# A change to a kernel

A Trainium2 kernel in raw Bass. Each change is traced through the code before it is run; then its result is given, and at the end why.

## The inputs

From the reference program:

~~~python
D_MODEL = 1024
BATCH = 1
SEQ = 512
DEPTH = 1
DEC_BATCH = 8
DEC_SEQ = 4
PAST_LEN = 2048
PAGE_SIZE = 128
LRU_WIDTH = D_MODEL // 2
LRU_BLOCKS = 8
LRU_BLOCK_W = LRU_WIDTH // LRU_BLOCKS
CONV_W = 4
RG_C = 8.0
ATTN_WIDTH = D_MODEL - LRU_WIDTH
HEAD_DIM = 64
N_HEADS = ATTN_WIDTH // HEAD_DIM
IDX_HEADS = 8
IDX_DIM = 64
TOPK_MAX = 256
QBLOCK = 128
D_FF = 4 * D_MODEL
ROPE_THETA = 10000.0
EPS = 1e-6
PROJ_SIZES = (LRU_WIDTH, LRU_WIDTH, ATTN_WIDTH, ATTN_WIDTH, ATTN_WIDTH, IDX_HEADS * IDX_DIM, IDX_DIM, IDX_HEADS)
D_IN_PROJ = sum(PROJ_SIZES)
kernel_name = 'hymba_rglru_dsa_step'
_drawn_inputs = setup_inputs
def setup_inputs(seed: int = 0) -> dict:
    key = jax.random.key(seed)
    ks = jax.random.split(key, 24)
    n_pages = PAST_LEN // PAGE_SIZE
    n_pool = (DEC_BATCH * n_pages * 5) // 4
    nrm = lambda k, shape, s: jax.random.normal(k, shape, jnp.float32) * s
    page_table = jax.random.permutation(ks[0], n_pool)[:DEC_BATCH * n_pages].reshape(DEC_BATCH, n_pages).astype(jnp.int32)
    u = jax.random.uniform(ks[1], (DEPTH, LRU_WIDTH), jnp.float32, 0.9, 0.999)
    a0 = u ** (1.0 / RG_C)
    lam = jnp.log(a0 / (1.0 - a0))
    return {
        'x_prompt': nrm(ks[2], (BATCH, SEQ, D_MODEL), 1.0),
        'x_sample': nrm(ks[3], (DEC_BATCH, DEC_SEQ, D_MODEL), 1.0),
        'cache_k': nrm(ks[4], (DEPTH, n_pool, PAGE_SIZE, N_HEADS, HEAD_DIM), 1.0),
        'cache_v': nrm(ks[5], (DEPTH, n_pool, PAGE_SIZE, N_HEADS, HEAD_DIM), 1.0),
        'cache_kidx': nrm(ks[6], (DEPTH, n_pool, PAGE_SIZE, IDX_DIM), 1.0),
        'state_h': nrm(ks[7], (DEPTH, DEC_BATCH, LRU_WIDTH), 0.5),
        'state_conv': nrm(ks[8], (DEPTH, DEC_BATCH, CONV_W - 1, LRU_WIDTH), 1.0),
        'page_table': page_table,
        'g_pre_mix': 1.0 + nrm(ks[9], (DEPTH, D_MODEL), 0.02),
        'w_in': nrm(ks[10], (DEPTH, D_MODEL, D_IN_PROJ), D_MODEL ** -0.5),
        'conv_w': nrm(ks[11], (DEPTH, CONV_W, LRU_WIDTH), CONV_W ** -0.5),
        'conv_b': nrm(ks[12], (DEPTH, LRU_WIDTH), 0.01),
        'w_a': nrm(ks[13], (DEPTH, LRU_BLOCKS, LRU_BLOCK_W, LRU_BLOCK_W), LRU_BLOCK_W ** -0.5),
        'b_a': nrm(ks[14], (DEPTH, LRU_WIDTH), 0.01),
        'w_i': nrm(ks[15], (DEPTH, LRU_BLOCKS, LRU_BLOCK_W, LRU_BLOCK_W), LRU_BLOCK_W ** -0.5),
        'b_i': nrm(ks[16], (DEPTH, LRU_WIDTH), 0.01),
        'lam': lam,
        'w_out': nrm(ks[17], (DEPTH, D_MODEL, D_MODEL), D_MODEL ** -0.5),
        'g_post_mix': 1.0 + nrm(ks[18], (DEPTH, D_MODEL), 0.02),
        'g_pre_ffn': 1.0 + nrm(ks[19], (DEPTH, D_MODEL), 0.02),
        'w_ff1': nrm(ks[20], (DEPTH, D_MODEL, D_FF), D_MODEL ** -0.5),
        'w_ff2': nrm(ks[21], (DEPTH, D_FF, D_MODEL), D_FF ** -0.5),
        'g_post_ffn': 1.0 + nrm(ks[22], (DEPTH, D_MODEL), 0.02),
    }
def setup_inputs(seed=0):
    import zlib
    import numpy as np
    out = dict(_drawn_inputs(seed))
    spreads = {}
    factors = {'b_a': 22.439, 'b_i': 8.0, 'g_post_mix': 10.704, 'g_pre_ffn': 39.181, 'g_post_ffn': 58.803}
    for name, (base, spread) in spreads.items():
        noise = np.random.default_rng([zlib.crc32(name.encode()), seed]).standard_normal(out[name].shape)
        drawn = base * np.exp(spread * noise) if base else spread * noise
        out[name] = __import__('jax').numpy.asarray(drawn.astype(out[name].dtype))
    for name, factor in factors.items():
        out[name] = (out[name] * factor).astype(out[name].dtype)
    return out
~~~

## The kernel

This version passes the check below. Parts that the changes do not touch are left out, as marked.

~~~python
from contextlib import ExitStack
import concourse.bass as bass
from concourse import mybir
P = 128
F32 = mybir.dt.float32
F32R = mybir.dt.float32r
I32 = mybir.dt.int32
ALU = mybir.AluOpType
ACT = mybir.ActivationFunctionType
AX_X = mybir.AxisListType.X
D_MODEL = 1024
SEQ = 512
DEC_BATCH = 8
DEC_SEQ = 4
NS = DEC_BATCH * DEC_SEQ
NT = SEQ + NS
HALF = NT // 2
PAST = 2048
PAGE = 128
NPG = PAST // PAGE
NPOOL = DEC_BATCH * NPG * 5 // 4
WIDTH = 512
CT = WIDTH // P
NH = 8
HD = 64
KT = D_MODEL // P
D_FF = 4 * D_MODEL
FT = D_FF // P
QB = SEQ // P
TOPK_P = min(256, SEQ // 4)
TOPK_S = min(256, (PAST + DEC_SEQ) // 4)
NKEY = PAST + NS
GRP = DEC_BATCH // 4
EPS = 1e-6
POOL_TILES = (2, 5)
POOL_RESTS = (1, 4)
RG_C = 8.0
OUT_OF_REACH = -2.0 ** 100
TAKEN = -3e38
XW = 3 + SEQ + DEC_BATCH * (3 + DEC_SEQ)
SCALE = HD ** -0.5
IDX_SCALE = (HD ** -0.5) * (NH ** -0.5)
G_PRE_MIX, G_POST_MIX, G_PRE_FFN, G_POST_FFN = 0, 8, 16, 24
CONV_W0, CONV_B, B_A, B_I, LAM, H0, CONV0 = 32, 48, 52, 56, 60, 64, 96
NPAR = 192
E_QI, E_KW, E_Q, E_K, E_XL, E_GATE, E_V, E_WO, E_MIX = 0, 8, 10, 18, 26, 34, 42, 47, 63
HT = FT // 2
PIECE = KT * P
PIECES = 2 * (HT + 2 * KT)
SCP_AT = {1: 0, 2: 256, 3: 640}
KSTEPS = GRP * NPG
ATT_UNITS = QB * NH
SCAN_ROUNDS = (15, 22, 29)
def build(nc, xT_d, par_d, w_in_d, w_kw_d, w_out_d, w_mlp_d, wgate_d, ck_d, cv_d, ci_d, steps_d, ptT_d,
          ident_d, rope_d, causal_d, ind_d, newmask_d, keyoff_d, yT_d, kT_d, v_d, kiT_d, lru_d):
    with ExitStack() as ctx:
        def sb(name, shape, dt=F32):
            return ctx.enter_context(nc.sbuf_tensor(name, shape, dt))
        def sem(name):
            return ctx.enter_context(nc.semaphore(name))
        bank = [ctx.enter_context(nc.psum_tensor(f"bank{i}", [P, 512], F32)) for i in range(8)]
        start = {}
        def region(name, shape):
            start[name] = nc.sbuf_base
            return sb(name, shape)
        def over(name, shape, place, offset, dt=F32R):
            return nc.alloc_sbuf_tensor_at(name, shape, dt, offset=start[place] + 4 * offset)
        regX = region("regX", [P, KT * NT])
# ... lines 69 to 71 left out
        wring = region("wring", [P, 2, 4096])
        arena = region("arena", [P, 17872])
        hn_hi = over("hn_hi", [P, KT, NT], "regR", 0)
        hn_lo = over("hn_lo", [P, KT, NT], "regQ", 0)
        h_hi = over("h_hi", [P, HT * NT], "arena", 0)
        h_lo = over("h_lo", [P, HT * NT], "arena", HT * NT)
        w_raw = wring[:, 0, 0:2 * PIECE].rearrange("p (s c) -> p s c", s=2)
        w_hi = over("w_hi", [P, 2, PIECE], "wring", 4096)
        smask = over("smask", [NS, NKEY], "arena", 3 * 2048)
        w_lo = over("w_lo", [P, 2, PIECE], "wring", 4096 + 2 * PIECE)
        lx = sb("lx", [P, 6 * NT])
        scp = sb("scp", [P, 1152])
        qbd = sb("qbd", [P, DEC_BATCH, CT, 32])
        kwrow = sb("kwrow", [P, 5, 72])
        wgate = sb("wgate", [P, 2, CT, P])
        ident = sb("ident", [P, P])
# ... lines 88 to 110 left out
        def tiles(region, n=KT):
            return region[:, 0:n * NT].rearrange("p (k t) -> p k t", t=NT)
# ... lines 113 to 120 left out
        S = regX[:, 0:GRP * NKEY].rearrange("p (g c) -> p g c", g=GRP)
        R = regM[:, 0:GRP * NKEY].rearrange("p (g c) -> p g c", g=GRP)
        work_s = regM[0:NS, 4 * NT:4 * NT + NKEY]
        work_p = regM[:, 4 * NT:4 * NT + 1152]
        pT = regR[:, 0:GRP * 17 * P].rearrange("p (g r c) -> p g r c", g=GRP, r=17)
        at = 0
        def carve(n):
            nonlocal at
            at += n
            return arena[:, at - n:at]
        kv = carve(3 * 2048).rearrange("p (s b c) -> p s b c", s=3, b=4)
        kidx_in_sb = arena[:, 0:4096].rearrange("p (b c) -> p b c", b=4)
        scs = carve(NKEY)[0:NS, :]
        kT = carve(CT * NT).rearrange("p (k t) -> p k t", t=NT)
        v = carve(5 * 512).rearrange("p (j c) -> p j c", j=5)
# ... lines 136 to 154 left out
        wslot = [wring[:, s, :].rearrange("p (k c) -> p k c", k=KT) for s in range(2)]
# ... lines 156 to 160 left out
        w_in = [sem("w_in_even"), sem("w_in_odd")]
        kidx_in = sem("kidx_in")
        q_placed = sem("q_placed")
        kv_in = [sem(f"kv_in{i}") for i in range(3)]
        x_again = sem("x_again")
        stored = sem("stored")
        state_stored = sem("state_stored")
        gemm_mm = sem("gemm_mm")
# ... lines 169 to 196 left out
        kx_tr = sem("kx_tr")
# ... lines 198 to 207 left out
        k_mm = sem("k_mm")
# ... lines 209 to 232 left out
        sm_ev = sem("sm_ev")
        smax_rd = sem("smax_rd")
        se_rd = sem("se_rd")
        st_tr = sem("st_tr")
        st_ev = sem("st_ev")
        v_mm = sem("v_mm")
# ... lines 239 to 262 left out
        N_CONST = 8
        w_src = [w_in_d[i] for i in range(6)] + [w_out_d[i] for i in range(2)]
        @block.sync
        def _(eng):
            for i in range(4):
                c = slice(i * 2 * NT, (i + 1) * 2 * NT)
                eng.dma_start(regX[:, c], xT_d[:, c]).then_inc(x_in[i], 16)
            eng.dma_start(wring[:, 0, :], w_src[0]).then_inc(w_in[0], 16)
            eng.dma_start(steps[:, :], steps_d).then_inc(steps_in, 16)
            eng.dma_start(pt_own[:, :], bass.AP(tensor=ptT_d.tensor, offset=0, ap=[[DEC_BATCH, NPG], [0, 8], [1, DEC_BATCH]])).then_inc(const_in, 16)
            eng.dma_start(keyoff[:, :], keyoff_d).then_inc(const_in, 16)
            eng.dma_start(wkw, w_kw_d).then_inc(kw_in, 16)
            eng.dma_start(lx[:, 4 * NT:6 * NT], rope_d).then_inc(const_in, 16)
            eng.dma_start(ident[:, :], ident_d).then_inc(const_in, 16)
            eng.dma_start(causal[:, :], causal_d).then_inc(const_in, 16)
            eng.dma_start(ind[:, :, :], ind_d).then_inc(const_in, 16)
            eng.dma_start(newmask[:, :], newmask_d).then_inc(const_in, 16)
            eng.dma_start(wgate[:, :, :, :], wgate_d).then_inc(const_in, 16)
            eng.dma_start(wring[:, 1, :], w_src[1]).then_inc(w_in[1], 16)
            page_regs = [eng.alloc_register(f"page{b4}") for b4 in range(4)]
            def stream(s, slot, table, freed, uses):
                eng.load(page_regs, steps[0:1, bass.ds(s * 4, 4)])
                page = [eng.snap(r, min_val=0, max_val=NPOOL - 1) for r in page_regs]
                if freed is not None:
                    eng.wait_ge(freed, uses)
                for b4 in range(4):
                    eng.dma_start(kv[:, slot, b4, :], table[bass.ds(page[b4], 1), :, :].rearrange("a p c -> p (a c)")).then_inc(kv_in[slot], 16)
            eng.wait_ge(steps_in, 16)
            stream(0, 2, ck_d, None, 0)
            stream(1, 0, ck_d, kx_tr, 16)
            stream(2, 1, ck_d, kx_tr, 16)
            with eng.Fori(0, 9) as i:
                for j in range(3):
                    stream(i * 3 + (3 + j), (j + 2) % 3, ck_d, k_mm, i * 3 + (j + 1))
            for s in (30, 31):
                stream(s, (s + 2) % 3, ck_d, k_mm, s - 2)
            for s in range(3):
                stream(s, (s + KSTEPS + 2) % 3, cv_d, k_mm, KSTEPS - 2 + s)
            with eng.Fori(0, 9) as i:
                for j in range(3):
                    stream(i * 3 + (3 + j), (j + KSTEPS + 2) % 3, cv_d, v_mm, i * 3 + (j + 1))
            for s in (30, 31):
                stream(s, (s + KSTEPS + 2) % 3, cv_d, v_mm, s - 2)
            eng.wait_ge(gemm_mm, E_WO + 8)
            for s in range(2):
                eng.dma_start(w_raw[:, s, :], w_mlp_d[s]).then_inc(piece_in[s], 16)
            with eng.Fori(0, PIECES // 2 - 1) as i:
                for s in range(2):
                    eng.wait_ge(w_lo_rd, i * 2 + (s + 1))
                    eng.dma_start(w_raw[:, s, :], w_mlp_d[bass.ds(i * 2 + (2 + s), 1), :, :].rearrange("a p c -> p (a c)")).then_inc(piece_in[s], 16)
            for k in range(KT):
                if k in POOL_TILES:
# ... lines 315 to 322 left out
        def _(eng):
            steps = [0]
            def link(ins):
                steps[0] += 1
                ins.then_inc(pool_step, 1)
                eng.wait_ge(pool_step, steps[0])
            def gather(dst, rows, index, landed):
                eng.indirect_dma_start(dst, None, rows, bass.IndirectOffsetOnAxis(ap=index, axis=0)).then_inc(landed, 16)
            nc.gpsimd.memset(regQ[:, :], 0.0)
            nc.gpsimd.memset(pTp_at[:, 0:512], 0.0)
# ... lines 333 to 337 left out
            def rope(t, out, parts=P):
                r, w = raw[0:parts, t % 2, :], swp[0:parts, t % 2, :]
                eng.wait_ge(gemm_ev, 2 * t + 2)
                nc.gpsimd.tensor_tensor(r, r, cosT[0:parts, :], ALU.mult)
                link(nc.gpsimd.tensor_tensor(w, w, sinT[0:parts, :], ALU.mult))
                nc.gpsimd.tensor_tensor(out, r, w, ALU.add).then_inc(rope_out, 1)
# ... lines 344 to 346 left out
            rope(4, kiT[0:HD, :], HD)
            eng.wait_ge(kx_tr, 8)
            for b in range(4):
                gather(kidx_in_sb[:, b, :], ci_rows, row_i[:, 4 + b:5 + b], kidx_in)
# ... lines 351 to 357 left out
            for c in range(CT):
# ... lines 359 to 378 left out
                nc.gpsimd.tensor_tensor(u0, u0, ga[:, 0:DEC_BATCH], ALU.add).then_inc(u_rd, 1)
            eng.wait_ge(gemm_ev, E_WO)
            eng.dma_start(v_d[0:SEQ, :].rearrange("(j p) c -> p j c", p=P), v[:, 0:4, :]).then_inc(state_stored, 16)
            eng.dma_start(v_d[SEQ:NT, :], v[0:NS, 4, :]).then_inc(state_stored, 16)
# ... lines 383 to 386 left out
                nc.gpsimd.tensor_copy(pack[:, c, 28:36], xl[:, c, SEQ:NT].rearrange("p (b t) -> p b t", t=DEC_SEQ)[:, :, DEC_SEQ - 1]).then_inc(pk_rd, 1)
            eng.wait_ge(pk_rd, 4)
            eng.dma_start(lru_d, pack[:, :, :]).then_inc(state_stored, 16)
            eng.wait_ge(st_tr, 10)
            eng.dma_start(regX[:, :], xT_d).then_inc(x_again, 16)
            for u in range(ATT_UNITS):
                eng.wait_ge(pa_r, u + 1)
                if u >= 4:
                    eng.wait_ge(pa_t, u - 3)
                nc.gpsimd.tensor_scalar(diag[:, u % 4, :], ident[:, :], stat[:, u % 4, 3:4], None, ALU.mult).then_inc(pa_n, 1)
            def residual(k, branch, n):
                eng.wait_ge(rstd_rd, n)
                link(nc.gpsimd.tensor_tensor(branch[:, k, :], branch[:, k, :], rstd, ALU.mult))
                return nc.gpsimd.tensor_tensor(xT[:, k, :], xT[:, k, :], branch[:, k, :], ALU.add)
            eng.wait_ge(x_again, 16)
            for k in POOL_TILES:
                residual(k, oT, 2).then_inc(x1_pool, 1)
# ... lines 404 to 420 left out
        def _(eng):
            steps = [0]
            def link(ins):
                steps[0] += 1
                ins.then_inc(act_step, 1)
                eng.wait_ge(act_step, steps[0])
            def gemm_out(e):
                eng.wait_ge(gemm_mm, e + 1)
                return bank[e % 4]
            eng.dma_start(par[:, :], par_d).then_inc(par_in, 16)
# ... lines 431 to 433 left out
            def root_mean_square(n):
                eng.wait_ge(ssq_mm, n)
                eng.wait_ge(averager_rd, 1)
                for hf in range(2):
                    nc.scalar.activation(rstd[:, hf * HALF:(hf + 1) * HALF], bank[4 + hf][:, 0:HALF], ACT.Sqrt,
                                         bias=eps[:, 0:1]).then_inc(rms_rd, 1)
# ... lines 440 to 458 left out
                        last = nc.scalar.copy(kw[HD:HD + NH, c], src[HD:HD + NH, 0:HALF])
                    last.then_inc(gemm_ev, 1)
            def load_block(n):
                eng.dma_start(wring[:, n % 2, :], w_src[n]).then_inc(w_in[n % 2], 16)
            def place_queries(t, m, compact):
                eng.wait_ge(rope_out, t + 1)
                nc.scalar.copy(qz[0:HD, 2 * m, :], raw[0:HD, t % 2, 0:SEQ])
                nc.scalar.copy(qz[HD:P, 2 * m + 1, :], raw[HD:P, t % 2, 0:SEQ])
                nc.scalar.copy(compact[:, m, :], raw[:, t % 2, SEQ:NT]).then_inc(q_placed, 1)
            eng.wait_ge(zero_rd, 1)
            for t in range(5):
# ... lines 470 to 477 left out
            nc.scalar.copy(kw[0:HD, :], kiT[0:HD, :])
            nc.scalar.copy(kiT[HD:P, :], kiT[0:HD, :]).then_inc(ki_dup, 1)
            eng.wait_ge(q_placed, CT)
            for e in range(2):
# ... lines 482 to 492 left out
            for g in range(GRP):
                for u in range(8):
                    eng.wait_ge(kx_tr, 8 * g + u + 1)
                    if g == 1 and u == 0:
                        eng.wait_ge(kd_mm, 5)
                    nc.scalar.copy(kidxT[:, u // 2, (u % 2) * 512:(u % 2) * 512 + 512], bank[4 + u % 2][:, :]).then_inc(kx_ev, 1)
                for d in range(5):
                    eng.wait_ge(kd_mm, 5 * g + d + 1)
# ... lines 501 to 536 left out
            def lru_gates(c, u):
                gate, hf = u // 2, u % 2
                eng.wait_ge(lg_mm, 4 * c + u + 1)
                bias = par[:, (B_A, B_I)[gate] + c:(B_A, B_I)[gate] + c + 1]
                nc.scalar.activation((ga, gi)[gate][:, hf * HALF:(hf + 1) * HALF], bank[6 + u % 2][:, 0:HALF],
                                     ACT.Sigmoid, bias=bias).then_inc(lg_ev, 1)
            def lru_decay(c):
                if c == 0:
                    eng.wait_ge(sp_rd, 1)
                eng.wait_ge(lg_ev, 4 * c + 4)
                link(nc.scalar.activation(aa, ga, ACT.Exp, scale=sp[:, c:c + 1]))
                nc.scalar.activation(dd, aa, ACT.Square)
                nc.scalar.activation(ga, ga, ACT.Tanh, scale=sp[:, c:c + 1]).then_inc(tanh_rd, 1)
            def lru_root(c):
                eng.wait_ge(dd_rd, c + 1)
                nc.scalar.activation(dd, dd, ACT.Sqrt, scale=-1.0).then_inc(root_rd, 1)
            def unit_end(unit):
                c, stage = unit // 3, unit % 3
                if unit >= 0 and stage == 1:
                    lru_gates(c, 0)
                    lru_gates(c, 1)
                for i in range(2):
                    sample_scores(8 + 2 * unit + i)
                if unit >= 0 and stage == 0:
                    lru_taps(c)
                elif unit >= 0 and stage == 1:
                    lru_gates(c, 2)
                    lru_gates(c, 3)
                    lru_decay(c)
                elif unit >= 0:
                    lru_root(c)
            def sample_scores(s):
                eng.wait_ge(k_mm, s + 1)
                nc.scalar.mul(S[:, s // NPG, (s % NPG) * P:(s % NPG + 1) * P], bank[4 + s % 2][:, 0:P], SCALE).then_inc(k_ev, 1)
            for m in range(CT):
# ... lines 572 to 575 left out
            for m in range(CT):
                for hf in range(2):
                    e = E_XL + 2 * m + hf
                    src = gemm_out(e)
                    if hf == 0:
                        nc.scalar.copy(xl[:, m, 3:3 + HALF], src[:, 0:HALF]).then_inc(gemm_ev, 1)
                    else:
                        n = SEQ - HALF
                        nc.scalar.copy(xl[:, m, 3 + HALF:3 + SEQ], src[:, 0:n])
                        dst = xl[:, m, 3 + SEQ:XW].rearrange("p (b w) -> p b w", w=3 + DEC_SEQ)[:, :, 3:3 + DEC_SEQ]
                        nc.scalar.copy(dst, src[:, n:n + NS].rearrange("p (b t) -> p b t", t=DEC_SEQ)).then_inc(gemm_ev, 1)
                unit_end(m)
            load_block(5)
# ... lines 589 to 592 left out
                        eng.wait_ge(ks_mm, 5)
                    nc.scalar.activation(mixT[:, m, hf * HALF:(hf + 1) * HALF], src[:, 0:HALF], ACT.Gelu_apprx_tanh).then_inc(gemm_ev, 1)
                unit_end(4 + m)
            load_block(6)
            for j in range(5):
                src = gemm_out(E_V + j)
                n = P if j < 4 else NS
                nc.scalar.copy(v[0:n, j, :], src[0:n, :]).then_inc(gemm_ev, 1)
                if j < 4:
                    unit_end(8 + j)
            load_block(7)
            for g in range(GRP):
                eng.wait_ge(kn_mm, g + 1)
                nc.scalar.mul(S[:, g, PAST:NKEY], bank[4 + g][:, 0:NS], SCALE).then_inc(kn_ev, 1)
            for g in range(GRP):
                eng.wait_ge(smax_rd, g + 1)
                nc.scalar.activation(S[:, g, :], S[:, g, :], ACT.Exp, bias=sstat[:, g, 6:7], accum_out=sstat[:, g, 7:8]).then_inc(se_rd, 1)
            for g in range(GRP):
                for q in range(5):
                    n = 5 * g + q
                    eng.wait_ge(st_tr, n + 1)
                    if q < 4:
                        ins = nc.scalar.copy(pT[:, g, 4 * q:4 * q + 4, :], bank[2 + n % 2][:, :].rearrange("p (r c) -> p r c", r=4))
                    else:
                        ins = nc.scalar.copy(pT[0:NS, g, 16, :], bank[2 + n % 2][0:NS, 0:P])
                    ins.then_inc(st_ev, 1)
            def exponentials(u):
                nk = P * (u // NH + 1)
                eng.wait_ge(pa_m, u + 1)
                nc.scalar.activation(probs[u % 4][:, 0:nk], probs[u % 4][:, 0:nk], ACT.Exp, bias=stat[:, u % 4, 1:2],
                                     accum_out=stat[:, u % 4, 2:3]).then_inc(pa_e, 1)
            def transposed_out(u):
                nk = P * (u // NH + 1)
                eng.wait_ge(pa_t, u + 1)
                if u == 0:
                    eng.wait_ge(kd_mm, 10)
                nc.scalar.copy(probsT[u % 4][:, 0:nk], bank[6 + u % 2][:, 0:nk]).then_inc(pa_te, 1)
            for u in range(ATT_UNITS + 2):
                if u < ATT_UNITS:
                    exponentials(u)
                if u >= 2:
                    transposed_out(u - 2)
            for g in range(GRP):
                eng.wait_ge(so_tr, g + 1)
# ... lines 637 to 643 left out
            for m in range(KT):
                for hf in range(2):
# ... lines 646 to 648 left out
                    nc.scalar.activation(sqT[:, m, c], src[:, 0:HALF], ACT.Square).then_inc(gemm_ev, 1)
            def round_piece(n, parity, freed, uses):
                eng.wait_ge(freed, uses)
                eng.wait_ge(piece_in[parity], (n - parity) * 8 + 16)
                nc.scalar.copy(w_hi[:, parity, :], w_raw[:, parity, :]).then_inc(w_hi_rd, 1)
            root_mean_square(2)
            for n in range(2):
# ... lines 656 to 665 left out
            for k in range(KT):
                eng.wait_ge(hn_f, k + 1)
                nc.scalar.copy(hn_hi[:, k, :], normed[:, k % 4, :]).then_inc(hn_hi_rd, 1)
            def rectify(j, parity, wait=True):
                for hf in range(2):
                    u = j * 2 + hf
                    if hf == 0 and wait:
                        eng.wait_ge(h_sq, j - 1)
                    eng.wait_ge(h_mm, u + 1)
                    nc.scalar.activation(relu_t[:, parity, hf * HALF:(hf + 1) * HALF], bank[(2 * parity + hf) % 4][:, 0:HALF], ACT.Relu).then_inc(h_ev, 1)
            def round_hidden(j, half, parity):
                eng.wait_ge(h_sq, j + 1)
                nc.scalar.copy(h_hi[:, bass.ds((j - half * HT) * NT, NT)], square_t[:, parity, :]).then_inc(h_hi_rd, 1)
            def weighted(v, parity, hf):
                eng.wait_ge(f_mm, v + 1)
                return bank[(2 * parity + hf) % 4][:, 0:HALF]
# ... lines 682 to 699 left out
                def output(m, parity, last=False):
                    if half == 0:
                        for hf in range(2):
                            src = weighted(m * 2 + (v0 + hf), parity, hf)
                            nc.scalar.copy(regM[:, bass.ds(m * NT + hf * HALF, HALF)], src).then_inc(f_ev, 1)
                    else:
                        for hf in range(2):
                            eng.wait_ge(f_add, m * 2 + (hf + 1))
                            c = m * NT + hf * HALF
                            nc.scalar.activation(regQ[:, bass.ds(c, HALF)], regM[:, bass.ds(c, HALF)], ACT.Square).then_inc(f_sq, 1)
# ... lines 710 to 725 left out
            def link(ins):
                steps[0] += 1
                ins.then_inc(dve_step, 1)
                eng.wait_ge(dve_step, steps[0])
# ... lines 730 to 734 left out
            def inverse_rms(n):
                for hf in range(2):
                    c = slice(hf * HALF, (hf + 1) * HALF)
                    eng.wait_ge(rms_rd, 2 * n - 1 + hf)
                    ins = vec.reciprocal(rstd[:, c], rstd[:, c])
                ins.then_inc(rstd_rd, 1)
                eng.wait_ge(rstd_rd, n)
# ... lines 742 to 816 left out
            def scan(c):
                eng.wait_ge(u_rd, c + 1)
                vec.tensor_tensor_scan(xl[:, c, 0:NT], aa, gi, 0.0, ALU.mult, ALU.add).then_inc(scan_rd, 1)
# ... lines 820 to 841 left out
            def masked(u):
                n, h = u // NH, u % NH
                nk = P * (n + 1)
                mask = causal[:, :] if n == 0 else scp[:, SCP_AT[n]:SCP_AT[n] + nk]
                eng.wait_ge(pa_s, u + 1)
                if u >= 4:
                    eng.wait_ge(pa_t, u - 3)
                link(vec.tensor_tensor_reduce(out=probs[u % 4][:, 0:nk], in0=bank[4 + u % 2][:, 0:nk], in1=mask, scale=SCALE, scalar=TAKEN,
                                              op0=ALU.add, op1=ALU.max, accum_out=stat[:, u % 4, 0:1]))
                vec.tensor_scalar(stat[:, u % 4, 1:2], stat[:, u % 4, 0:1], -1.0, None, ALU.mult).then_inc(pa_m, 1)
            def row_sum(u):
                eng.wait_ge(pa_e, u + 1)
                vec.reciprocal(stat[:, u % 4, 3:4], stat[:, u % 4, 2:3]).then_inc(pa_r, 1)
            def pair_out(w):
                eng.wait_ge(pa_o, w + 1)
                n, m = w // CT, w % CT
                vec.tensor_copy(mixT[:, 4 + m, n * P:(n + 1) * P], bank[w % 2][:, 0:P]).then_inc(pa_oe, 1)
# ... lines 859 to 877 left out
            def rest_of_piece(n, parity):
                eng.wait_ge(w_hi_rd, n + 1)
                vec.tensor_tensor(w_lo[:, parity, :], w_raw[:, parity, :], w_hi[:, parity, :].bitcast(F32), ALU.subtract).then_inc(w_lo_rd, 1)
# ... lines 881 to 885 left out
            def rest_of_input(k):
                if k not in POOL_RESTS:
                    eng.wait_ge(hn_hi_rd, k + 1)
                    vec.tensor_tensor(hn_lo[:, k, :], normed[:, k % 4, :], hn_hi[:, k, :].bitcast(F32), ALU.subtract).then_inc(hn_lo_rd, 1)
# ... lines 890 to 900 left out
            def rest_of_hidden(j, half, parity):
                at = bass.ds((j - half * HT) * NT, NT)
                eng.wait_ge(h_hi_rd, j + 1)
                vec.tensor_tensor(h_lo[:, at], square_t[:, parity, :], h_hi[:, at].bitcast(F32), ALU.subtract).then_inc(h_lo_rd, 1)
# ... lines 905 to 917 left out
                def add_output(m, parity):
                    if half == 1:
                        for hf in range(2):
                            out = regM[:, bass.ds(m * NT + hf * HALF, HALF)]
                            eng.wait_ge(f_mm, m * 2 + (v0 + hf + 1))
                            vec.tensor_tensor(out, out, bank[(2 * parity + hf) % 4][:, 0:HALF], ALU.add).then_inc(f_add, 1)
# ... lines 924 to 940 left out
        def _(eng):
            pe = nc.tensor
            def mean_square(squares, k):
                for hf in range(2):
                    ins = pe.matmul(bank[4 + hf][:, 0:HALF], averager[:, :], squares[:, k, hf * HALF:(hf + 1) * HALF],
                                    start=(k == 0), stop=(k == KT - 1))
                if k == KT - 1:
                    ins.then_inc(ssq_mm, 1)
            def slot_free(e):
                if e >= 4:
                    eng.wait_ge(gemm_ev, e - 3)
            def product(e, hf, lhs, rhs, parts=P):
                slot_free(e)
                for k in range(KT):
                    ins = pe.matmul(bank[e % 4][0:parts, 0:HALF], lhs(k), rhs[:, k, hf * HALF:(hf + 1) * HALF],
                                    start=(k == 0), stop=(k == KT - 1))
                ins.then_inc(gemm_mm, 1)
            def tile_product(e, w, m, rhs):
                for hf in range(2):
                    product(e + hf, hf, lambda k: w[:, k, m * P:(m + 1) * P], rhs)
            def weights(n):
                eng.wait_ge(w_in[n % 2], 16 * (n // 2 + 1))
                return wslot[n % 2]
            eng.wait_ge(averager_rd, 1)
            for k in range(KT):
                eng.wait_ge((sq_even, sq_odd)[k % 2], k // 2 + 1)
# ... lines 967 to 986 left out
            for u in range(24):
# ... lines 988 to 991 left out
                elif u == 1:
                    eng.wait_ge(wm_rd, 1)
                pe.matmul(bank[6 + u % 2][:, 0:nk], qz[:, h, n * P:(n + 1) * P], kiT[:, 0:nk], start=True, stop=True).then_inc(pi_mm, 1)
            eng.wait_ge(qis_rd, 1)
            for g in range(GRP):
                eng.wait_ge(kidx_in, 64 * (g + 1))
                for u in range(8):
# ... lines 999 to 1001 left out
                    for j in range(4):
                        ins = pe.transpose(bank[4 + u % 2][:, j * P:(j + 1) * P],
                                           kidx_in_sb[:, u // 2, ((u % 2) * 4 + j) * P:((u % 2) * 4 + j + 1) * P], ident[:, :])
                    ins.then_inc(kx_tr, 1)
                eng.wait_ge(kx_ev, 8 * g + 8)
                for d in range(5):
# ... lines 1008 to 1031 left out
            def key_scores(s):
# ... lines 1033 to 1039 left out
                for m in range(CT):
                    for b4 in range(4):
                        ins = pe.matmul(bank[4 + s % 2][32 * b4:32 * b4 + 32, 0:P], qbd[:, 4 * (s // NPG) + b4, m, :],
                                        kv[:, slot, b4, m * P:(m + 1) * P], start=(m == 0), stop=(m == CT - 1))
                ins.then_inc(k_mm, 1)
            def lru_gate(c, u):
                n = 4 * c + u
                if u == 0:
                    eng.wait_ge(xc_rd, c + 1)
                if n >= 2:
                    eng.wait_ge(lg_ev, n - 1)
                hf = u % 2
                pe.matmul(bank[6 + n % 2][:, 0:HALF], wgate[:, u // 2, c, :], xc[:, hf * HALF:(hf + 1) * HALF],
                          start=True, stop=True).then_inc(lg_mm, 1)
            def unit_end(unit):
                gates = unit >= 0 and unit % 3 == 1
                if gates:
                    lru_gate(unit // 3, 0)
                    lru_gate(unit // 3, 1)
                for i in range(2):
                    key_scores(8 + 2 * unit + i)
                if gates:
                    lru_gate(unit // 3, 2)
                    lru_gate(unit // 3, 3)
# ... lines 1064 to 1069 left out
            for j in range(5):
# ... lines 1071 to 1073 left out
                for k in range(KT):
                    ins = pe.matmul(bank[e % 4][0:n, :], hnT[:, k, j * P:j * P + n], w[:, k, :], start=(k == 0), stop=(k == KT - 1))
                ins.then_inc(gemm_mm, 1)
                if j < 4:
                    unit_end(8 + j)
            eng.wait_ge(rope_out, 13)
            for g in range(GRP):
                eng.wait_ge(k_ev, KSTEPS)
                for m in range(CT):
                    for b4 in range(4):
# ... lines 1084 to 1086 left out
            eng.wait_ge(smask_rd, 1)
            eng.wait_ge(gemm_ev, E_WO)
            for g in range(GRP):
                for c in range(5):
                    n = 5 * g + c
                    cols = slice(c * 512, min((c + 1) * 512, NKEY))
                    if n >= 2:
                        eng.wait_ge(sm_ev, n - 1)
                    pe.matmul(bank[2 + n % 2][:, 0:cols.stop - cols.start], ind_r[:, g, :], smask[:, cols], start=True, stop=True).then_inc(sm_mm, 1)
            eng.wait_ge(sm_ev, 10)
            for g in range(GRP):
                eng.wait_ge(se_rd, g + 1)
                for q in range(5):
                    n = 5 * g + q
                    if n >= 2:
                        eng.wait_ge(st_ev, n - 1)
                    if q < 4:
                        for r in range(4 * q, 4 * q + 4):
                            ins = pe.transpose(bank[2 + n % 2][:, (r % 4) * P:(r % 4 + 1) * P], S[:, g, r * P:(r + 1) * P], ident[:, :])
                    else:
                        ins = pe.transpose(bank[2 + n % 2][0:NS, 0:P], S[:, g, PAST:NKEY], ident[:, :])
                    ins.then_inc(st_tr, 1)
            def value_products(s):
                g, r = s // NPG, s % NPG
                t = s + KSTEPS
                slot = (t + 2) % 3
                eng.wait_ge(kv_in[slot], 64 * (t // 3 + 1))
                for b4 in range(4):
                    ins = pe.matmul(bank[2 + g][32 * b4:32 * b4 + 32, :], pT[:, g, r, 32 * b4:32 * b4 + 32], kv[:, slot, b4, :],
                                    start=(r == 0), stop=False)
                if r == NPG - 1:
                    for b4 in range(4):
                        ins = pe.matmul(bank[2 + g][32 * b4:32 * b4 + 32, :], pT[0:NS, g, 16, 32 * b4:32 * b4 + 32], v[0:NS, 4, :],
                                        start=False, stop=True)
                ins.then_inc(v_mm, 1)
            eng.wait_ge(st_ev, 10)
            def att_scores(u):
                n, h = u // NH, u % NH
                if u >= 2:
                    eng.wait_ge(pa_m, u - 1)
                else:
                    eng.wait_ge(kn_ev, GRP)
                pe.matmul(bank[4 + u % 2][:, 0:P * (n + 1)], qz[:, h, n * P:(n + 1) * P], kT[:, h // 2, 0:P * (n + 1)],
                          start=True, stop=True).then_inc(pa_s, 1)
            def att_transposes(u):
                n = u // NH
                eng.wait_ge(pa_n, u + 1)
                if u >= 2:
                    eng.wait_ge(pa_te, u - 1)
                else:
                    eng.wait_ge(lg_ev, 16)
                for j in range(n + 1):
                    ins = pe.matmul(bank[6 + u % 2][:, j * P:(j + 1) * P], probs[u % 4][:, j * P:(j + 1) * P], diag[:, u % 4, :],
                                    start=True, stop=True)
                ins.then_inc(pa_t, 1)
            def att_values(u):
                n, h = u // NH, u % NH
                w_ = u // 2
                eng.wait_ge(pa_te, u + 1)
                if w_ >= 2:
                    eng.wait_ge(pa_oe, w_ - 1)
                else:
                    eng.wait_ge(gemm_ev, E_WO)
                p0 = HD * (h % 2)
                for j in range(n + 1):
                    ins = pe.matmul(bank[w_ % 2][p0:p0 + HD, 0:P], v[:, j, h * HD:(h + 1) * HD], probsT[u % 4][:, j * P:(j + 1) * P],
                                    start=(j == 0), stop=(j == n))
                if h % 2:
                    ins.then_inc(pa_o, 1)
            for u in range(ATT_UNITS + 3):
                if u < ATT_UNITS:
                    att_scores(u)
                if 2 <= u < ATT_UNITS + 2:
                    att_transposes(u - 2)
                if u >= 3:
                    att_values(u - 3)
                if u < KSTEPS:
                    value_products(u)
            for g in range(GRP):
                eng.wait_ge(so_rd, g + 1)
                if g == 0:
                    eng.wait_ge(pa_te, ATT_UNITS)
                for m in range(CT):
                    ins = pe.transpose(bank[6 + g][:, m * P:(m + 1) * P], so[:, g, m * P:(m + 1) * P], ident[:, :])
                ins.then_inc(so_tr, 1)
            eng.wait_ge(so_ev, GRP)
            eng.wait_ge(pa_oe, ATT_UNITS // 2)
            eng.wait_ge(pk_rd, CT)
            eng.wait_ge(st_ev, 10)
            for n in (6, 7):
                w = weights(n)
                for m in range(CT):
                    tile = CT * (n - 6) + m
                    tile_product(E_WO + 2 * tile, w, m, mixT)
                    if tile >= 1:
                        eng.wait_ge(gemm_ev, E_WO + 2 * tile)
                        mean_square(sqT, tile - 1)
            eng.wait_ge(gemm_ev, E_MIX)
# ... lines 1185 to 1189 left out
            def three_passes(out, w, rhs_hi, rhs_lo, first, last):
                passes = ((w_hi, rhs_hi), (w_hi, rhs_lo), (w_lo, rhs_hi))
                for k in range(KT):
                    for i, (lhs, rhs) in enumerate(passes):
                        ins = pe.matmul(out, lhs[:, w, k * P:(k + 1) * P], rhs(k), start=(first and k == 0 and i == 0),
                                        stop=(last and k == KT - 1 and i == 2))
                return ins
            def hidden_tile(j, n, parity, wait=True):
                eng.wait_ge(w_lo_rd, n + 1)
                for hf in range(2):
                    if wait:
                        eng.wait_ge(h_ev, j * 2 + (hf - 3))
                    c = slice(hf * HALF, (hf + 1) * HALF)
                    three_passes(bank[2 * parity + hf][:, 0:HALF], parity, lambda k: hn_hi[:, k, c], lambda k: hn_lo[:, k, c],
                                 True, True).then_inc(h_mm, 1)
# ... lines 1205 to 1210 left out
                        def part(h):
                            return lambda k: h[:, (piece * KT + k) * NT + hf * HALF:(piece * KT + k) * NT + (hf + 1) * HALF]
# ... lines 1213 to 1241 left out
                def squares_of(m, start=False, stop=False):
                    for hf in range(2):
                        eng.wait_ge(f_sq, m * 2 + (hf + 1))
                        ins = pe.matmul(bank[4 + hf][:, 0:HALF], averager[:, :], regQ[:, bass.ds(m * NT + hf * HALF, HALF)], start=start, stop=stop)
                    return ins
# ... lines 1247 to 1257 left out
def kernel(x_prompt, x_sample, cache_k, cache_v, cache_kidx, state_h, state_conv, page_table, g_pre_mix, w_in, conv_w,
# ... lines 1259 to 1265 left out
        w_in=w_in, w_out=w_out, w1=w_ff1, w2=w_ff2, conv_w=conv_w, w_a=w_a, w_i=w_i).items()}
    tokens = np.concatenate([a["x_prompt"].reshape(SEQ, D_MODEL), a["x_sample"].reshape(NS, D_MODEL)])
    xT = tokens.T.reshape(KT, P, NT).transpose(1, 0, 2).reshape(P, KT * NT)
    def by_channel(x, *rest):
        return np.asarray(x).reshape(-1, P).T
# ... lines 1271 to 1274 left out
    def blocks(w, cols):
        k, n = w.shape
        return w.reshape(k // P, P, n // cols, cols).transpose(2, 1, 0, 3).reshape(n // cols, P, -1)
# ... lines 1278 to 1292 left out
    pos = np.concatenate([np.arange(SEQ), np.tile(PAST + np.arange(DEC_SEQ), DEC_BATCH)]).astype(f4)
    ang = (pos[None, :] * freq[:, None]).astype(f4)
    cos, sin = np.cos(ang), np.sin(ang)
    rope = np.concatenate([np.tile(cos, (4, 1)), np.tile(np.concatenate([-sin, sin]), (2, 1))], axis=1).astype(f4)
# ... lines 1297 to 1312 left out
    args = [nc.dram_tensor(k, x.shape, mybir.dt.from_np(x.dtype), kind="ExternalInput").ap() for k, x in arrays.items()]
    outs = [(P, KT, NT), (P, CT, NT), (NT, WIDTH), (HD, NT), (P, CT, 36)]
    for i, shape in enumerate(outs):
        args.append(nc.dram_tensor(f"out_{i}", shape, F32, kind="ExternalOutput").ap())
# ... lines 1317 to 1330 left out
~~~

## The check

Each version is built for the chip and then run in the instruction-level simulator with its race detector on. The run must end, and the outputs must be finite and agree with the reference within bounds. A version can fail by a data race, a semaphore race, a deadlock, NaN or inf, wrong values, a read of memory that it has not written, or a refusal by the build. The simulator fills memory that was never written with NaN and refuses most reads of bytes that still belong to an earlier tile.

## Change 1, to the kernel above

~~~diff
--- before.py
+++ after.py
@@ -35,6 +35,7 @@
 POOL_TILES = (2, 5)
 POOL_RESTS = (1, 4)
 RG_C = 8.0
+BLOCK_SLOT = (0, 1, 0, 1, 0, 1, 1, 0)
 OUT_OF_REACH = -2.0 ** 100
 TAKEN = -3e38
 XW = 3 + SEQ + DEC_BATCH * (3 + DEC_SEQ)
@@ -50,7 +51,8 @@
 SCP_AT = {1: 0, 2: 256, 3: 640}
 KSTEPS = GRP * NPG
 ATT_UNITS = QB * NH
-SCAN_ROUNDS = (15, 22, 29)
+V_SLOTS = 5
+SCAN_ROUNDS = (11, 18, 25)
 def build(nc, xT_d, par_d, w_in_d, w_kw_d, w_out_d, w_mlp_d, wgate_d, ck_d, cv_d, ci_d, steps_d, ptT_d,
           ident_d, rope_d, causal_d, ind_d, newmask_d, keyoff_d, yT_d, kT_d, v_d, kiT_d, lru_d):
     with ExitStack() as ctx:
@@ -75,10 +77,10 @@
         hn_lo = over("hn_lo", [P, KT, NT], "regQ", 0)
         h_hi = over("h_hi", [P, HT * NT], "arena", 0)
         h_lo = over("h_lo", [P, HT * NT], "arena", HT * NT)
-        w_raw = wring[:, 0, 0:2 * PIECE].rearrange("p (s c) -> p s c", s=2)
-        w_hi = over("w_hi", [P, 2, PIECE], "wring", 4096)
+        w_raw = wring[:, 1, 0:2 * PIECE].rearrange("p (s c) -> p s c", s=2)
+        w_hi = over("w_hi", [P, 2, PIECE], "wring", 0)
         smask = over("smask", [NS, NKEY], "arena", 3 * 2048)
-        w_lo = over("w_lo", [P, 2, PIECE], "wring", 4096 + 2 * PIECE)
+        w_lo = over("w_lo", [P, 2, PIECE], "wring", 2 * PIECE)
         lx = sb("lx", [P, 6 * NT])
         scp = sb("scp", [P, 1152])
         qbd = sb("qbd", [P, DEC_BATCH, CT, 32])
@@ -129,6 +131,7 @@
             at += n
             return arena[:, at - n:at]
         kv = carve(3 * 2048).rearrange("p (s b c) -> p s b c", s=3, b=4)
+        v_slot = [kv[:, 1], kv[:, 2], kv[:, 0]] + [wring[:, 0, i * 2048:(i + 1) * 2048].rearrange("p (b c) -> p b c", b=4) for i in range(2)]
         kidx_in_sb = arena[:, 0:4096].rearrange("p (b c) -> p b c", b=4)
         scs = carve(NKEY)[0:NS, :]
         kT = carve(CT * NT).rearrange("p (k t) -> p k t", t=NT)
@@ -162,6 +165,7 @@
         kidx_in = sem("kidx_in")
         q_placed = sem("q_placed")
         kv_in = [sem(f"kv_in{i}") for i in range(3)]
+        v_in = [sem(f"v_in{i}") for i in range(V_SLOTS)]
         x_again = sem("x_again")
         stored = sem("stored")
         state_stored = sem("state_stored")
@@ -280,29 +284,37 @@
             eng.dma_start(wgate[:, :, :, :], wgate_d).then_inc(const_in, 16)
             eng.dma_start(wring[:, 1, :], w_src[1]).then_inc(w_in[1], 16)
             page_regs = [eng.alloc_register(f"page{b4}") for b4 in range(4)]
-            def stream(s, slot, table, freed, uses):
+            def stream(s, slot, landed, table, freed, uses):
                 eng.load(page_regs, steps[0:1, bass.ds(s * 4, 4)])
                 page = [eng.snap(r, min_val=0, max_val=NPOOL - 1) for r in page_regs]
                 if freed is not None:
                     eng.wait_ge(freed, uses)
                 for b4 in range(4):
-                    eng.dma_start(kv[:, slot, b4, :], table[bass.ds(page[b4], 1), :, :].rearrange("a p c -> p (a c)")).then_inc(kv_in[slot], 16)
+                    eng.dma_start(slot[:, b4, :], table[bass.ds(page[b4], 1), :, :].rearrange("a p c -> p (a c)")).then_inc(landed, 16)
+            def keys(s, slot, freed, uses):
+                stream(s, kv[:, slot], kv_in[slot], ck_d, freed, uses)
+            def values(s, slot, freed, uses):
+                stream(s, v_slot[slot], v_in[slot], cv_d, freed, uses)
             eng.wait_ge(steps_in, 16)
-            stream(0, 2, ck_d, None, 0)
-            stream(1, 0, ck_d, kx_tr, 16)
-            stream(2, 1, ck_d, kx_tr, 16)
+            keys(0, 2, None, 0)
+            keys(1, 0, kx_tr, 16)
+            keys(2, 1, kx_tr, 16)
             with eng.Fori(0, 9) as i:
                 for j in range(3):
-                    stream(i * 3 + (3 + j), (j + 2) % 3, ck_d, k_mm, i * 3 + (j + 1))
+                    keys(i * 3 + (3 + j), (j + 2) % 3, k_mm, i * 3 + (j + 1))
             for s in (30, 31):
-                stream(s, (s + 2) % 3, ck_d, k_mm, s - 2)
+                keys(s, (s + 2) % 3, k_mm, s - 2)
             for s in range(3):
-                stream(s, (s + KSTEPS + 2) % 3, cv_d, k_mm, KSTEPS - 2 + s)
-            with eng.Fori(0, 9) as i:
-                for j in range(3):
-                    stream(i * 3 + (3 + j), (j + KSTEPS + 2) % 3, cv_d, v_mm, i * 3 + (j + 1))
+                values(s, s, k_mm, KSTEPS - 2 + s)
+            for s in range(3, V_SLOTS):
+                values(s, s, gemm_mm, E_V)
+            with eng.Fori(0, 5) as i:
+                for j in range(V_SLOTS):
+                    values(i * V_SLOTS + (V_SLOTS + j), j, v_mm, i * V_SLOTS + (j + 1))
             for s in (30, 31):
-                stream(s, (s + KSTEPS + 2) % 3, cv_d, v_mm, s - 2)
+                values(s, s % V_SLOTS, v_mm, s - V_SLOTS + 1)
+            eng.wait_ge(v_mm, KSTEPS - 2)
+            eng.dma_start(wring[:, 0, :], w_src[7]).then_inc(w_in[0], 16)
             eng.wait_ge(gemm_mm, E_WO + 8)
             for s in range(2):
                 eng.dma_start(w_raw[:, s, :], w_mlp_d[s]).then_inc(piece_in[s], 16)
@@ -459,7 +471,8 @@
                         last = nc.scalar.copy(kw[HD:HD + NH, c], src[HD:HD + NH, 0:HALF])
                     last.then_inc(gemm_ev, 1)
             def load_block(n):
-                eng.dma_start(wring[:, n % 2, :], w_src[n]).then_inc(w_in[n % 2], 16)
+                slot = BLOCK_SLOT[n]
+                eng.dma_start(wring[:, slot, :], w_src[n]).then_inc(w_in[slot], 16)
             def place_queries(t, m, compact):
                 eng.wait_ge(rope_out, t + 1)
                 nc.scalar.copy(qz[0:HD, 2 * m, :], raw[0:HD, t % 2, 0:SEQ])
@@ -593,29 +606,29 @@
                         eng.wait_ge(ks_mm, 5)
                     nc.scalar.activation(mixT[:, m, hf * HALF:(hf + 1) * HALF], src[:, 0:HALF], ACT.Gelu_apprx_tanh).then_inc(gemm_ev, 1)
                 unit_end(4 + m)
-            load_block(6)
             for j in range(5):
                 src = gemm_out(E_V + j)
                 n = P if j < 4 else NS
                 nc.scalar.copy(v[0:n, j, :], src[0:n, :]).then_inc(gemm_ev, 1)
                 if j < 4:
                     unit_end(8 + j)
-            load_block(7)
+            eng.wait_ge(gemm_mm, E_WO)
+            load_block(6)
             for g in range(GRP):
                 eng.wait_ge(kn_mm, g + 1)
                 nc.scalar.mul(S[:, g, PAST:NKEY], bank[4 + g][:, 0:NS], SCALE).then_inc(kn_ev, 1)
             for g in range(GRP):
                 eng.wait_ge(smax_rd, g + 1)
                 nc.scalar.activation(S[:, g, :], S[:, g, :], ACT.Exp, bias=sstat[:, g, 6:7], accum_out=sstat[:, g, 7:8]).then_inc(se_rd, 1)
-            for g in range(GRP):
-                for q in range(5):
-                    n = 5 * g + q
-                    eng.wait_ge(st_tr, n + 1)
-                    if q < 4:
-                        ins = nc.scalar.copy(pT[:, g, 4 * q:4 * q + 4, :], bank[2 + n % 2][:, :].rearrange("p (r c) -> p r c", r=4))
-                    else:
-                        ins = nc.scalar.copy(pT[0:NS, g, 16, :], bank[2 + n % 2][0:NS, 0:P])
-                    ins.then_inc(st_ev, 1)
+            def sample_transposed(n):
+                g, q = n // 5, n % 5
+                b_ = bank[2 + (n % 2 if g == 0 else 1)]
+                eng.wait_ge(st_tr, n + 1)
+                if q < 4:
+                    ins = nc.scalar.copy(pT[:, g, 4 * q:4 * q + 4, :], b_[:, :].rearrange("p (r c) -> p r c", r=4))
+                else:
+                    ins = nc.scalar.copy(pT[0:NS, g, 16, :], b_[0:NS, 0:P])
+                ins.then_inc(st_ev, 1)
             def exponentials(u):
                 nk = P * (u // NH + 1)
                 eng.wait_ge(pa_m, u + 1)
@@ -630,6 +643,8 @@
             for u in range(ATT_UNITS + 2):
                 if u < ATT_UNITS:
                     exponentials(u)
+                if u < 10:
+                    sample_transposed(u)
                 if u >= 2:
                     transposed_out(u - 2)
             for g in range(GRP):
@@ -959,8 +974,9 @@
                 for hf in range(2):
                     product(e + hf, hf, lambda k: w[:, k, m * P:(m + 1) * P], rhs)
             def weights(n):
-                eng.wait_ge(w_in[n % 2], 16 * (n // 2 + 1))
-                return wslot[n % 2]
+                slot = BLOCK_SLOT[n]
+                eng.wait_ge(w_in[slot], 16 * BLOCK_SLOT[:n + 1].count(slot))
+                return wslot[slot]
             eng.wait_ge(averager_rd, 1)
             for k in range(KT):
                 eng.wait_ge((sq_even, sq_odd)[k % 2], k // 2 + 1)
@@ -1093,33 +1109,33 @@
                     if n >= 2:
                         eng.wait_ge(sm_ev, n - 1)
                     pe.matmul(bank[2 + n % 2][:, 0:cols.stop - cols.start], ind_r[:, g, :], smask[:, cols], start=True, stop=True).then_inc(sm_mm, 1)
-            eng.wait_ge(sm_ev, 10)
-            for g in range(GRP):
-                eng.wait_ge(se_rd, g + 1)
-                for q in range(5):
-                    n = 5 * g + q
-                    if n >= 2:
-                        eng.wait_ge(st_ev, n - 1)
-                    if q < 4:
-                        for r in range(4 * q, 4 * q + 4):
-                            ins = pe.transpose(bank[2 + n % 2][:, (r % 4) * P:(r % 4 + 1) * P], S[:, g, r * P:(r + 1) * P], ident[:, :])
-                    else:
-                        ins = pe.transpose(bank[2 + n % 2][0:NS, 0:P], S[:, g, PAST:NKEY], ident[:, :])
-                    ins.then_inc(st_tr, 1)
+            def sample_transposes(n):
+                g, q = n // 5, n % 5
+                b_ = bank[2 + (n % 2 if g == 0 else 1)]
+                if q == 0:
+                    eng.wait_ge(sm_ev, 10)
+                    eng.wait_ge(se_rd, g + 1)
+                if n >= 2:
+                    eng.wait_ge(st_ev, n - 1 if n <= 5 else n)
+                if q < 4:
+                    for r in range(4 * q, 4 * q + 4):
+                        ins = pe.transpose(b_[:, (r % 4) * P:(r % 4 + 1) * P], S[:, g, r * P:(r + 1) * P], ident[:, :])
+                else:
+                    ins = pe.transpose(b_[0:NS, 0:P], S[:, g, PAST:NKEY], ident[:, :])
+                ins.then_inc(st_tr, 1)
             def value_products(s):
                 g, r = s // NPG, s % NPG
-                t = s + KSTEPS
-                slot = (t + 2) % 3
-                eng.wait_ge(kv_in[slot], 64 * (t // 3 + 1))
+                eng.wait_ge(v_in[s % V_SLOTS], 64 * (s // V_SLOTS + 1))
+                if r == 0:
+                    eng.wait_ge(st_ev, 5 * g + 5)
                 for b4 in range(4):
-                    ins = pe.matmul(bank[2 + g][32 * b4:32 * b4 + 32, :], pT[:, g, r, 32 * b4:32 * b4 + 32], kv[:, slot, b4, :],
+                    ins = pe.matmul(bank[2 + g][32 * b4:32 * b4 + 32, :], pT[:, g, r, 32 * b4:32 * b4 + 32], v_slot[s % V_SLOTS][:, b4, :],
                                     start=(r == 0), stop=False)
                 if r == NPG - 1:
                     for b4 in range(4):
                         ins = pe.matmul(bank[2 + g][32 * b4:32 * b4 + 32, :], pT[0:NS, g, 16, 32 * b4:32 * b4 + 32], v[0:NS, 4, :],
                                         start=False, stop=True)
                 ins.then_inc(v_mm, 1)
-            eng.wait_ge(st_ev, 10)
             def att_scores(u):
                 n, h = u // NH, u % NH
                 if u >= 2:
@@ -1153,15 +1169,17 @@
                                     start=(j == 0), stop=(j == n))
                 if h % 2:
                     ins.then_inc(pa_o, 1)
-            for u in range(ATT_UNITS + 3):
+            for u in range(KSTEPS + 5):
                 if u < ATT_UNITS:
                     att_scores(u)
+                if u < 10:
+                    sample_transposes(u)
                 if 2 <= u < ATT_UNITS + 2:
                     att_transposes(u - 2)
-                if u >= 3:
+                if 3 <= u < ATT_UNITS + 3:
                     att_values(u - 3)
-                if u < KSTEPS:
-                    value_products(u)
+                if u >= 5:
+                    value_products(u - 5)
             for g in range(GRP):
                 eng.wait_ge(so_rd, g + 1)
                 if g == 0:
~~~

### Trace

**Step 1. Inventory of hunks.**
- Constants: `BLOCK_SLOT` maps weight blocks to the two `wring` halves; `V_SLOTS = 5`; `SCAN_ROUNDS` becomes (11, 18, 25).
- `w_raw` moves to `wring` half 1; `w_hi` and `w_lo` move to half 0.
- `v_slot`: five views, three on `kv` and two on `wring[:, 0]`. Five new semaphores `v_in`.
- Sync queue: `stream` is split into `keys` and `values`; value loads rotate over five slots, freed by `k_mm`, `gemm_mm` or `v_mm`. Block 7 is now loaded here after `v_mm` 30.
- Scalar queue: `load_block` and `weights` use `BLOCK_SLOT`; block 6 loads after `gemm_mm` 47; the evacuations of the sample transposes (`st_ev`) move into the attention unit loop.
- Tensor queue: the sample transposes (`st_tr`, banks 2 and 3) move into the attention loop, one per u; `value_products` is delayed by five; `wait_ge(st_ev, 10)` before the loop is removed.

**Step 2. Weight block counts.** Half 0 holds blocks 0, 2, 4, 7 and half 1 holds 1, 3, 5, 6. `weights(6)` waits `w_in[1]` for 16·4 = 64 and `weights(7)` waits `w_in[0]` for 64. Each half receives exactly four loads of 16, so both waits can be met, and neither can be met by a later load.

**Step 3. Do value slots 3 and 4 overwrite a weight block still in use?** Half 0 last held block 4, the gate weights. The gate products are e = 34 to 41, so `gemm_mm` 42 follows the last one. `values(s, s, gemm_mm, E_V)` waits for 42, which closes this.

**Step 4. First three value slots.** Keys use slot (s+2)%3: key 29 in 1, key 30 in 2, key 31 in 0. `v_slot` begins kv 1, kv 2, kv 0, and the waits are `k_mm` 30, 31, 32. Each names precisely the key step that last read that slot.

**Step 5. Value ring.** For i = 0, j = 0: s = 5, slot 0, wait `v_mm` 1, so step 0 is read. For i = 2, j = 3: s = 18, slot 3, wait 14, so step 13 is read. For i = 4, j = 4: s = 29, wait 25. Then s = 30 waits 26 and s = 31 waits 27. The reader waits 64·(s//5+1); for s = 30 that is 448, and slot 0 receives seven loads of 64. The ring is consistent.

**Step 6. Block 7 and the MLP buffers.** The last users of value slots 3 and 4 are s = 28 and 29, so `eng.wait_ge(v_mm, KSTEPS - 2)` = 30 clears half 0. `w_raw` in half 1 is loaded after `gemm_mm` 55, when block 6 has been consumed by its eight products. `w_hi` spans floats 0 to 2047 of half 0 and `w_lo` 2048 to 4095. `w_hi` is written after `root_mean_square(2)`, whose `ssq_mm` comes after the output products. No overlap is found.

**Step 7. Banks in the new interleave.** Group 0 alternates banks 2 and 3; group 1 uses bank 3 alone. n = 5 waits `st_ev` 4, so n = 3 has left bank 3; n = 6 waits 6, so n = 5 has left it. `value_products(0)` writes bank 2 after `st_ev` 5, by which time n = 4 has left. `value_products(16)` writes bank 3 after `st_ev` 10. The bank order holds by these waits, if the loop runs.

**Step 8. Scalar against tensor in the interleave.** Scalar does `exponentials(u)`, `sample_transposed(u)`, `transposed_out(u - 2)`. Tensor at u does `att_scores(u)`, `sample_transposes(u)`, then `att_transposes(u - 2)`. At u = 2 the tensor queue needs `pa_m` 1 and `st_ev` 1, both available from units 0 and 1. These two queues do not block each other up to this point.

**Step 9. Who else waits on `st_tr`?** The Pool queue does, in code the diff does not touch:
`eng.wait_ge(st_tr, 10)`
`eng.dma_start(regX[:, :], xT_d).then_inc(x_again, 16)`
and only then `for u in range(ATT_UNITS):` with `nc.gpsimd.tensor_scalar(diag[:, u % 4, :], ...).then_inc(pa_n, 1)`. The wait protects `S`, which lies in `regX`. In the old order, all ten transposes preceded the attention loop, so the wait could be met before any `diag` was needed.

Could Pool make `diag` for unit 0 earlier? A queue's own waits are taken in program order, and the `diag` instruction stands behind the wait for 10. No other printed line increments `pa_n`.

**Step 10. Run of the new loop.** Tensor:
- u = 0: `att_scores(0)`, `sample_transposes(0)`, `st_tr` 1.
- u = 1: `att_scores(1)`, `sample_transposes(1)`, `st_tr` 2.
- u = 2: `att_scores(2)`, `sample_transposes(2)`, `st_tr` 3, then `att_transposes(0)`, which begins `eng.wait_ge(pa_n, u + 1)`, that is `pa_n` 1.

Pool is held at `st_tr` 10 with the value 3. `st_tr` 10 needs `sample_transposes(9)` at u = 9, which stands behind the wait for `pa_n` 1 in the tensor queue. `pa_n` 1 stands behind `st_tr` 10 in the Pool queue. The cycle is closed and independent of timing. The Trainium skill's page on debugging hangs names an unsatisfiable set of semaphore waits as a usual cause of a hang.

**Step 11. Can anything release it?** The scalar queue soon waits for `st_tr` 4 or `pa_t` 1; the vector queue is held by `pa_t` at unit 4; the sync queue waits for `v_mm`, of which none has occurred, since `value_products(0)` comes at u = 5. None of these increments `st_tr` or `pa_n`.

**Step 12. Remaining places.** The lines using `SCAN_ROUNDS` on the vector queue are left out, and nothing is claimed about them. They cannot supply `st_tr`, whose increment sits on the transposes.

**Step 13. Weighing.** The slot, bank and weight changes hold up on the printed lines. The interleaved transposes against the unchanged Pool wait of 10 form a cycle on every schedule, met at u = 2, before any output is complete. The forecast is a deadlock.

Verdict before the run: it deadlocks (chance of passing: 3 in 100).

### Result

The version deadlocked.

~~~text
DeadlockException: Deadlock detected!
simulate(): machine quiescent with 9 timeline(s) still parked — deadlock:
  Core 0: PE waits for PL, PL waits for PE.
  The program has branches, so an instruction said to be still to come may never run.
  Core 0: PE is stuck at I-4902 (EventSemaphore, just before kernel.py:1155): pa_n (Sem181) is 0 and must be >= 1. PL I-1040 (TensorScalarPtr, kernel.py:408) would add 1, but comes 1 instruction after I-1038, where PL is stuck; 31 more instructions would add to it.
  Core 0: PL is stuck at I-1038 (DMACopy, kernel.py:403): st_tr (Sem191) is 3 and must be >= 10. PE I-4910 (Matmult, kernel.py:1122) would add 1, but comes 6 instructions after I-4902, where PE is stuck; 6 more instructions would add to it.
  Core 0: SP is stuck at I-7124 (FusedRegOps, just before kernel.py:293): v_mm (Sem193) is 0 and must be >= 1. PE I-4947 (Matmult, kernel.py:1132) would add 1, but comes 31 instructions after I-4902, where PE is stuck; 31 more instructions would add to it.
  Core 0: DVE is stuck at I-3003 (CustomDveAnt, kernel.py:864): pa_s (Sem178) is 3 and must be >= 4. PE I-4905 (Matmult, kernel.py:1145) would add 1, but comes 2 instructions after I-4902, where PE is stuck; 28 more instructions would add to it.
  Core 0: ACT is stuck at I-1794 (EventSemaphore, just before kernel.py:642): pa_t (Sem183) is 0 and must be >= 1. PE I-4903 (
~~~

## Trying a fix

Steps 9 and 10 found this fault. The message matches: PE at I-4902 needs `pa_n` 1 but sees 0; PL at I-1038 needs `st_tr` 10 but sees 3. The wait and its `regX` reload must move behind enough `diag` units; unit 10 leaves slack.

~~~diff
--- before.py
+++ after.py
@@ -400,7 +400,8 @@
             eng.wait_ge(pk_rd, 4)
             eng.dma_start(lru_d, pack[:, :, :]).then_inc(state_stored, 16)
-            eng.wait_ge(st_tr, 10)
-            eng.dma_start(regX[:, :], xT_d).then_inc(x_again, 16)
             for u in range(ATT_UNITS):
+                if u == 10:
+                    eng.wait_ge(st_tr, 10)
+                    eng.dma_start(regX[:, :], xT_d).then_inc(x_again, 16)
                 eng.wait_ge(pa_r, u + 1)
                 if u >= 4:
~~~

`sample_transposes(9)` stands behind `att_transposes(6)`, which needs only `pa_n` 7. Pool gives ten before its wait, so the cycle opens, and `regX` is still reloaded only after all reads of `S` by the transposes. The risk is a second fault later in the loop: the placement of `probsT` and the vector queue's rounds rest on left-out lines. The printed counts and bank waits agree, so a pass is likely. Chance of passing: 83 in 100.

The patched version passed the check.

The pass confirms that moving the wait and the reload to unit 10 opens the cycle, though the patched version was not run on a chip. The patch cures the fault: the wait still orders the reload after the reads of `S` by the transposes. It gives up the reload's place ahead of the `diag` loop, nothing of the change. No second place to mend shows. The left-out lines were passed but not tested alone.

## Why change 1 failed

The deciding rule comes from the code and the message: each queue passes its waits in program order, so a full count cannot be demanded ahead of work that the remaining producers themselves need. Before the change all ten transposes preceded PE's attention loop, and that order kept Pool's wait safe.

A chip would hang on the failing version too (not run): the Trainium skill's page on debugging hangs lists an unsatisfiable set of semaphore waits as a cause.

The trace in hindsight. Steps 9 and 10 decided it. Step 1 lists `weights` under the Scalar queue, but it is defined and used in the tensor queue. Step 11 is false in one detail. "the vector queue is held by `pa_t` at unit 4": DVE is parked earlier, on `pa_s` 4, which is `masked(3)`, because `att_scores(3)` lies behind PE's wait. Its conclusion, that none of them releases the cycle, still holds.

The patched version keeps the slot, bank and weight lines that steps 2 to 7 trace, and it passed the simulator. Step 13's "before any output is complete" does not hold: Pool issues the `v_d` and `lru_d` stores ahead of the wait on `st_tr` where it is parked, so those outputs do not depend on the cycle. The forecast of a deadlock is unaffected.

To carry over. When producers of a semaphore move into a loop, find every wait on that semaphore in the other queues, and check whether the full count is demanded ahead of something an early trip of that loop needs.
